# A change to a kernel

A Trainium2 kernel in raw Bass. Each change is traced through the code before it is run; then its result is given, and at the end why.

## The inputs

From the reference program:

~~~python
D_MODEL = 1024
BATCH = 1
SEQ = 256
DEPTH = 2
NORM_EPS = 1e-6
N_MOD = 6
Q_BLOCK = 128
NEG_INF = -1e30
SSD_HEADS = 16
SSD_HEAD_DIM = 64
SSD_INNER = SSD_HEADS * SSD_HEAD_DIM
SSD_STATE = 128
SSD_GROUPS = 2
SSD_CONV = 4
SSD_CONV_CH = SSD_INNER + 2 * SSD_GROUPS * SSD_STATE
SSD_CHUNK = 128
MLA_HEADS = 8
MLA_Q_RANK = 384
MLA_KV_RANK = 256
MLA_NOPE = 64
MLA_ROPE = 32
MLA_V = 64
ROPE_THETA = 10000.0
GLA_HEADS = 4
GLA_DK = 128
GLA_DV = 256
GLA_GATE_RANK = 16
GLA_GATE_NORM = 16.0
GLA_CHUNK = 64
NSA_HEADS = 8
NSA_GROUPS = 2
NSA_HEAD_DIM = 64
NSA_CMP_BLOCK = 32
NSA_CMP_STRIDE = 16
NSA_CMP_HIDDEN = 256
NSA_SEL_BLOCK = 64
NSA_N_SEL = 16
NSA_WINDOW = 512
NSA_FORCE = 1e4
FFN_HIDDEN = -(-8 * D_MODEL // (3 * 256)) * 256
L0_SIZES = (SSD_INNER, SSD_CONV_CH, SSD_HEADS, MLA_Q_RANK, MLA_KV_RANK, MLA_ROPE)
L0_IN = sum(L0_SIZES)
L0_CAT = SSD_INNER + MLA_HEADS * MLA_V
L1_IN = sum(L1_SIZES)
L1_CAT = GLA_HEADS * GLA_DV + NSA_HEADS * NSA_HEAD_DIM
DEPTH_2 = 1
def setup_inputs(seed=0):
    out = dict(first_inputs(seed))
    for name, value in second_inputs(seed + 1).items():
        if name != "x":
            out[name + "_2"] = value
    return out
def setup_inputs(seed=0):
    import zlib
    import numpy as np
    out = dict(_drawn_inputs(seed))
    spreads = {}
    factors = {'l0_conv_b': 5.803,
     'l0_d_skip': 2.888,
     'l0_q_a_norm_g': 8.0,
     'l0_kv_a_norm_g': 3.098,
     'l1_ada_b': 2.788,
     'l1_b_gk': 8.0,
     'l1_cmp_pos': 3.804,
     'norm_mix_g_2': 8.0,
     'gmlp_norm_g_2': 8.0,
     'norm_xa_g_2': 8.0,
     'norm_mem_g_2': 8.0,
     'norm_ffn_g_2': 47.104,
     'final_g_2': 32.277}
    for name, (base, spread) in spreads.items():
        noise = np.random.default_rng([zlib.crc32(name.encode()), seed]).standard_normal(out[name].shape)
        drawn = base * np.exp(spread * noise) if base else spread * noise
        out[name] = jnp.asarray(drawn.astype(out[name].dtype))
    for name, factor in factors.items():
        out[name] = (out[name] * factor).astype(out[name].dtype)
    return out
~~~

## The kernel

This version passes the check below. Parts that the changes do not touch are left out, as marked.

~~~python
from contextlib import ExitStack
import numpy as np
import concourse.bass as bass
from concourse import mybir
F32 = mybir.dt.float32
F32R = mybir.dt.float32r
I32 = mybir.dt.int32
U32 = mybir.dt.uint32
ALU = mybir.AluOpType
ACT = mybir.ActivationFunctionType
AX = mybir.AxisListType.X
T = 256
EPS = 1e-6
NEG = -1e30
# ... lines 15 to 31 left out
KC = [("ident", 128), ("ones", 128), ("tri", 128), ("iota", 128), ("cneg", 128), ("eps", 1), ("one", 1),
# ... lines 33 to 58 left out
    out, at = {}, 0
# ... lines 60 to 65 left out
        self.of, self.first = {}, True
# ... lines 67 to 71 left out
    def at(self, *key):
        return self.of.get(key, (None, 1)) if self.first else self.of[key]
# ... lines 74 to 80 left out
        self.last = (self.sem, self.n)
# ... lines 82 to 87 left out
    def then_inc(self, sem, n):
        return self
    def wait_ge(self, sem, n):
        return self
# ... lines 92 to 96 left out
class Banks:
    def __init__(self, counts, tiles):
        self.counts, self.tiles, self.of = counts, tiles, {}
    def begin(self):
        self.turn, self.order, self.holds = 0, ALL, {}
    def take(self, e, *key):
        b = self.order[self.turn % len(self.order)]
        self.turn += 1
        self.hold(e, b, *key)
        return self.tiles[b]
# ... lines 107 to 109 left out
        self.of[key], self.holds[b] = b, key
    def tile(self, *key):
        return self.tiles[self.of[key]] if key in self.of else self.tiles[0]
# ... lines 113 to 148 left out
class Weights:
    def __init__(self, counts, D, raw, whi, wlo, slots):
# ... lines 151 to 154 left out
        def ahead(keys):
# ... lines 156 to 177 left out
    def last(self, name, i, width=128):
        at = i * width
# ... lines 180 to 193 left out
    def tile(self, e, name, i, width=128):
        at = i * width
        j = self.last(name, i, width)
        if j != self.at_pe:
            self.at_pe = j
            self.at_slab = max(self.at_slab, self.slab_no[self.blocks[j][:2]])
            e.wait_ge(*self.counts.at("lo", j))
        _, hi, lo, _ = self.parts(j)
        c = at % BLK
        return hi[:, c:c + width], lo[:, c:c + width], j if c + width == hi.shape[1] else None
# ... lines 204 to 210 left out
class Memory:
    def __init__(self, sb):
# ... lines 213 to 220 left out
        self.rs_t, self.small = sb("rs_t", [128, 1024]), sb("small", [128, 64])
# ... lines 222 to 232 left out
        def kc(name, i=0, n=None, rows=128):
            o, w = kco[name]
            return self.kc_t[0:rows, o + i:o + i + (w if n is None else n)]
        self.pv, self.kc = pv, kc
        self.ident, self.ones, self.tri, self.iota = kc("ident"), kc("ones"), kc("tri"), kc("iota")
        self.places()
    def alloc(self, n, *dims):
        ap = self.arena[:, self.top:self.top + n]
        self.top += n
        assert self.top <= NARENA, self.top
        if len(dims) == 2:
            return ap.rearrange("p (a b) -> p a b", a=dims[0])
        if len(dims) == 3:
            return ap.rearrange("p (a b c) -> p a b c", a=dims[0], b=dims[1])
        return ap
    def places(self):
        alloc = self.alloc
# ... lines 250 to 265 left out
    def first_layer(self):
        alloc = self.alloc
# ... lines 268 to 282 left out
        self.cd, self.last, self.sm = alloc(2048, 16, 128), alloc(16), alloc(512, 4, 128)
# ... lines 284 to 287 left out
    def second_layer(self):
        alloc = self.alloc
        self.nq, self.kcd, self.vcd = alloc(1024, 4, T), alloc(512, 2, T), alloc(512, 2, T)
        self.ksw, self.vsw, self.ng = alloc(512, 2, T), alloc(512, 2, T), alloc(48, 2, 24)
# ... lines 292 to 304 left out
        self.w2, self.zb, self.hid = alloc(256, 4, 64), alloc(480, 16, 30), alloc(256)[0:30, :]
        self.hk, self.hv, self.hvx = alloc(64, 4, 16), alloc(64, 4, 16), alloc(256, 2, 128)
        self.kcm, self.vb = alloc(16), alloc(512, 8, 64)
        assert self.top <= m_cmp2
# ... lines 309 to 315 stand in the diff
        self.gnb, self.mem = alloc(512), alloc(2048, 2, 1024)
        self.mq, self.mk, self.vt2, self.u = alloc(1024, 4, T), alloc(1024, 4, T), alloc(1024, 2, 512), alloc(1024, 4, T)
        self.gmv, self.ga, self.gb = alloc(1024, 2, 512), alloc(2048, 8, T), alloc(2048, 8, T)
# ... lines 319 to 321 left out
        alloc = self.alloc
# ... lines 323 to 357 left out
def bc(ap, dims):
    return ap.to_broadcast(dims)
# ... lines 360 to 374 left out
        P = Done(counts, {s: sem(f"matmul_{s}") for s in STAGES})
        V = Done(counts, {s: sem(f"vector_{s}") for s in STAGES})
        A = Done(counts, {s: sem(f"scalar_{s}") for s in STAGES})
        G = Done(counts, {s: sem(f"gpsimd_{s}") for s in STAGES})
        landed = {name: sem(f"landed_{name}") for name in LOADS}
# ... lines 380 to 385 left out
        banks = Banks(counts, psum)
# ... lines 387 to 407 left out
class Net:
    def __init__(self, m, psum, pairs, counts, P, V, A, G, landed, ada_landed, spilled, kept, out_sent, W, banks, D,
                 spill_dram, out):
        self.m, self.psum, self.pairs, self.at, self.P, self.V, self.A, self.G = m, psum, pairs, counts.at, P, V, A, G
        self.landed, self.ada_landed, self.spilled, self.kept, self.out_sent = landed, ada_landed, spilled, kept, out_sent
        self.W, self.banks, self.D, self.spill_dram, self.out = W, banks, D, spill_dram, out
# ... lines 414 to 456 left out
        ps = self.banks.take(e, name, i)
# ... lines 458 to 469 left out
        ps = self.banks.take(e, name, i)
# ... lines 471 to 524 left out
    def pe_out(self, e, name, ks, xh, xl, first, last, nm, split=None, ada=True):
# ... lines 526 to 589 left out
        ps = self.banks.take(e, nm, "heads")
# ... lines 591 to 623 left out
        ps = self.banks.take(e, "dt_cs")
# ... lines 625 to 630 left out
        ps = self.banks.take(e, "decay", h0)
# ... lines 632 to 635 left out
    def pe_ssd(self, e):
# ... lines 637 to 661 left out
        self.banks.order = ROT
        e.wait_ge(*self.at("xdd"))
        e.wait_ge(*self.at("out", "b_tok"))
        for g in range(2):
            ps = self.banks.take(e, "state", g)
            e.matmul(ps[:, :], m.b_tok[:, g, :], m.xdd[:, g * 512:(g + 1) * 512], start=True, stop=True,
                     skip_group_check=True).then_inc(*self.P(("full", "state", g)))
        self.pe_queries(e, 1)
        for i in range(0, 8, 2):
# ... lines 671 to 676 left out
            for i2 in range(2):
                for hh in range(2):
                    h = 2 * (i + i2) + hh
                    o = ps[64 * hh:64 * hh + 64, i2 * 256:i2 * 256 + 256]
                    e.matmul(o[:, 0:128], m.xd[:, 0, 64 * h:64 * h + 64], m.E[:, 0, h, :], start=True, stop=True,
                             skip_group_check=True)
                    e.matmul(o[:, 128:256], m.xd[:, 1, 64 * h:64 * h + 64], m.E[:, 1, h, :], start=True, stop=False,
                             skip_group_check=True)
                    t = e.matmul(o[:, 128:256], m.st[:, 64 * h:64 * h + 64], m.cd[:, h, :], start=False, stop=True,
                                 skip_group_check=True)
            t.then_inc(*self.P(("full", "y", i)))
        self.banks.order = ALL
# ... lines 689 to 703 left out
    def pe_mla(self, e):
# ... lines 705 to 709 left out
        for tt in range(2):
            ps = self.banks.take(e, "w_kvv", tt)
            for k in range(2):
                t = e.matmul(ps[:, :], m.kva[:, k, tt * 128:(tt + 1) * 128], w[:, k, :], start=k == 0, stop=k == 1,
                             skip_group_check=True)
# ... lines 715 to 717 left out
        self.banks.order = ROT
# ... lines 719 to 721 left out
        for qt in range(2):
            nk = 128 * (qt + 1)
            def score(out, h):
                return e.matmul(out, m.qn[0:96, h, qt * 128:(qt + 1) * 128], m.kn[0:96, h, 0:nk], start=True, stop=True,
                                skip_group_check=True)
# ... lines 727 to 734 left out
        for qt in range(2):
# ... lines 736 to 754 left out
        m, nm = self.m, f"ffn{layer}_post"
# ... lines 756 to 769 left out
        self.banks.order = ALL
# ... lines 771 to 782 left out
    def pe_gla(self, e):
# ... lines 784 to 803 left out
        ps = self.banks.take(e, "w_ngate")
# ... lines 805 to 835 left out
        for h in range(4):
            if h == 3:
                self.pe_pieces(e, 1)
            ps = self.banks.take(e, "gla_o", h)
            for vv in range(2):
                cols = slice(h * 256 + vv * 128, h * 256 + vv * 128 + 128)
                for tt in range(2):
                    base = vv * 256 + tt * 128
                    e.matmul(ps[:, base:base + 128], m.gv[:, tt, cols], m.att[:, 4 * tt + h, :], start=True, stop=False,
                             skip_group_check=True)
                    for c in [c for c in (2 * tt, 2 * tt + 1) if c]:
                        t = e.matmul(ps[:, base + 64 * (c % 2):base + 64 * (c % 2) + 64],
                                     m.gst[:, c - 1, h, vv * 128:(vv + 1) * 128], m.X[:, h, c * 64:(c + 1) * 64],
                                     start=False, stop=True, skip_group_check=True)
            t.then_inc(*self.P(("full", "gla_o", h)))
        self.P.mark("end", "gla", "P")
    def pe_cmp_hidden(self, e, kind):
        m = self.m
        e.wait_ge(*self.at("windows", kind))
        ps = self.banks.take(e, "cmp_hidden", kind)
        for i in range(2):
            w = self.W.whole(e, "cmp_w1", 2 * kind + i).rearrange("p (k c) -> p k c", k=8)
            for k in range(8):
                t = e.matmul(ps[0:30, 0:256], m.zb[:, 8 * i + k, :], w[:, k, :], start=i == 0 and k == 0,
                             stop=i == 1 and k == 7, skip_group_check=True)
            t.then_inc(*self.P(("whole", "cmp_w1", 2 * kind + i), *([("full", "cmp_hidden", kind)] if i else [])))
    def pe_cmp_turn(self, e, kind):
        m = self.m
        e.wait_ge(*self.at("out", "cmp_hidden", kind))
        ps = self.banks.take(e, "cmp_turn", kind)
# ... lines 866 to 879 stand in the diff
        def score(out, s):
            r = 64 * (s % 2)
            return e.matmul(out, m.nq[r:r + 64, s // 2, qt * 128:(qt + 1) * 128], m.ksw[r:r + 64, br, 0:nk], start=True,
                            stop=True, skip_group_check=True)
        self.pe_scores(e, f"nsa{qt}{br}", 8, nk, score)
# ... lines 885 to 897 stand in the diff
                    for kt in range(qt + 1):
                        t = e.matmul(ps[64 * g:64 * g + 64, j * 128:(j + 1) * 128],
                                     m.vsw[:, kt, 128 * br + 64 * g:128 * br + 64 * g + 64],
                                     m.PT1[br][:, kt, 2 * j + g, :], start=False, stop=br == 1 and kt == qt,
                                     skip_group_check=True)
        if 1 in branches:
            t.then_inc(*self.P(("full", f"nsa{qt}", "heads")))
    def pe_nsa(self, e):
# ... lines 906 to 908 left out
        self.banks.order = ROT
# ... lines 910 to 913 left out
        ps = self.banks.take(e, "kcm")
        for g in range(2):
            for ht in range(2):
                t = e.matmul(ps[64 * g:64 * g + 64, 0:16], m.w2[:, ht, :], m.hk[:, 2 * ht + g, :], start=ht == 0, stop=ht == 1,
                             skip_group_check=True)
        t.then_inc(*self.P(("full", "kcm")))
        ps = self.banks.take(e, "vb")
# ... lines 921 to 928 stand in the diff
            for br in range(2):
# ... lines 930 to 948 stand in the diff
        self.pe_gate_rows(e, "mix1_post", 1, 2, 1, 4)
        self.pe_heads_split(e, "nsa")
        self.pe_out(e, "w_out1b", range(4), m.hH, m.hL, False, True, "mix1_post")
# ... lines 952 to 955 left out
        self.banks.order = ALL
# ... lines 957 to 962 left out
    def pe_gmlp(self, e):
        m = self.m
        e.wait_ge(*self.at("gmlp_v"))
        for i in range(0, 4, 2):
            ps = self.banks.take(e, "gmlp", i)
            for i2 in range(2):
                for gg in range(2):
                    g = 2 * (i + i2) + gg
                    for c in range(2):
                        t = e.matmul(ps[64 * gg:64 * gg + 64, i2 * 256 + c * 128:i2 * 256 + c * 128 + 128],
                                     m.gmv[:, c, 64 * g:64 * g + 64], m.ws[:, g, :], start=True, stop=True,
                                     skip_group_check=True)
# ... lines 975 to 980 left out
        for qt in range(2):
# ... lines 982 to 999 left out
        self.banks.order = ACC
# ... lines 1001 to 1004 left out
        self.banks.order = ROT
# ... lines 1006 to 1010 left out
    def pe_xa(self, e):
# ... lines 1012 to 1019 left out
        def score(out, s):
            qt, h = divmod(s, 4)
            return e.matmul(out, m.mk[:, h, qt * 128:(qt + 1) * 128], m.mq[:, h, :], start=True, stop=True,
                            skip_group_check=True)
# ... lines 1024 to 1027 left out
        for qt in range(2):
# ... lines 1029 to 1040 left out
        self.banks.order = ALL
# ... lines 1042 to 1053 left out
        ps = self.banks.take(e, "key_scores", i)
# ... lines 1055 to 1062 left out
        ps = self.banks.take(e, "expert", i)
# ... lines 1064 to 1087 left out
        ps = self.banks.take(e, "gates", n)
# ... lines 1089 to 1096 left out
        self.banks.order = ROT
# ... lines 1098 to 1129 left out
    def ve_cuts(self, e, name, last, width=128):
        self.cut_lo(e, self.V, self.W.last(name, last, width) + 2)
    def ve_ada(self, e):
        m, V = self.m, self.V
# ... lines 1134 to 1171 left out
    def ve_out(self, e, name, ks, ahead=2):
# ... lines 1173 to 1193 left out
    def ve_normed(self, e, nm, gains, shifts, out, H, L, first=None):
        m, V = self.m, self.V
        if shifts is None:
            if first:
                self.cut_lo(e, V, self.W.last(first, 0) + 1)
            for jj in range(4):
                ps = self.banks.tile(nm, "turned", jj)
                e.wait_ge(*self.at("hi", nm, 2 * jj + 1))
                for j in (2 * jj, 2 * jj + 1):
                    e.scalar_tensor_tensor(out=L[:, j, :], in0=ps[:, (j % 2) * 256:(j % 2) * 256 + T],
                                           scalar=gains[:, j:j + 1], in1=H[:, j, :].bitcast(F32), op0=ALU.mult,
                                           op1=ALU.subtract).then_inc(
# ... lines 1206 to 1213 left out
        def low(jj):
# ... lines 1215 to 1217 left out
            e.tensor_tensor(out=L[:, pair, :], in0=out[:, pair, :], in1=H[:, pair, :].bitcast(F32),
                            op=ALU.subtract).then_inc(*V(("lo", nm, 2 * jj), ("lo", nm, 2 * jj + 1)))
# ... lines 1220 to 1228 left out
        m, V = self.m, self.V
# ... lines 1230 to 1234 left out
        m, V = self.m, self.V
# ... lines 1236 to 1239 left out
        m, V = self.m, self.V
# ... lines 1241 to 1245 left out
    def ve_update(self, e, nm, tt, half):
        m, V = self.m, self.V
# ... lines 1248 to 1250 left out
        e.scalar_tensor_tensor(out=m.x[:, tt, sl], in0=m.upd[:, tt, sl], scalar=m.small[:, 58 + tt:59 + tt],
# ... lines 1252 to 1268 left out
        m, V = self.m, self.V
# ... lines 1270 to 1273 left out
    def ve_sum(self, e, post, norm, ahead=None):
        self.ve_add_x(e, post, 0, 0)
        self.ve_add_x(e, post, 0, 1)
        if ahead is not None:
            self.cut_lo(e, self.V, ahead - 1)
        self.ve_add_x(e, post, 1, 0)
        self.ve_eps(e, norm, 0, 48)
        self.ve_unit(e, norm, 0, self.m.x)
        self.ve_add_x(e, post, 1, 1)
        if ahead is not None:
# ... lines 1284 to 1290 stand in the diff
        for g, hs in enumerate(groups):
            src = self.banks.tile(nm, "score", g)[:, 0:n * nk].rearrange("p (a k) -> p a k", a=n)
            e.wait_ge(*self.at("full", nm, "score", g))
            if bias is None:
                i = e.tensor_scalar(out=St[:, hs, 0:nk], in0=src, scalar1=scale, scalar2=None, op0=ALU.mult)
            else:
                i = e.scalar_tensor_tensor(out=St[:, hs, 0:nk], in0=src, scalar=scale, in1=bias(hs, n), op0=ALU.mult,
                                           op1=ALU.add)
            i.then_inc(*V(("out", nm, "score", g)))
# ... lines 1300 to 1305 stand in the diff
            sums = m.small[:, 8 + hs.start:8 + hs.stop:2]
            e.wait_ge(*self.at("exp", nm, g))
            e.reciprocal(sums, sums).then_inc(*V())
            if gate is not None:
                e.wait_ge(*V.last)
                e.tensor_tensor(out=sums, in0=sums, in1=gate[:, hs], op=ALU.mult).then_inc(*V())
            e.wait_ge(*V.last)
            for h in range(hs.start, hs.stop, 2):
                keys = [("prob", nm, g)] if h + 2 >= hs.stop else []
                e.tensor_scalar(out=St[:, h, 0:nk], in0=St[:, h, 0:nk], scalar1=m.small[:, 8 + h:9 + h], scalar2=None,
                                op0=ALU.mult).then_inc(*V(*keys))
    def ve_turn(self, e, nm, nh, nk, PT):
        for h0 in range(4, nh, 8):
# ... lines 1319 to 1322 left out
    def ve_bank_split(self, e, nm, H, L, qt):
        src = self.banks.tile(nm, "heads")[:, :].rearrange("p (a q) -> p a q", a=4)
        h, l_ = (x[:, 0:4, qt * 128:(qt + 1) * 128] for x in (H, L))
        e.wait_ge(*self.at("hi", nm, "heads"))
        e.tensor_tensor(out=l_, in0=src, in1=h.bitcast(F32), op=ALU.subtract).then_inc(*self.V(("out", nm, "heads")))
    def ve_pro(self, e):
        m, V = self.m, self.V
# ... lines 1330 to 1335 left out
        e.tensor_scalar(out=m.ang, in0=m.pos, scalar1=m.kc("inv"), scalar2=None, op0=ALU.mult).then_inc(*V())
# ... lines 1337 to 1339 left out
        e.tensor_scalar(out=m.kk, in0=m.kk, scalar1=MAGIC, scalar2=None, op0=ALU.subtract).then_inc(*V())
# ... lines 1341 to 1381 left out
        e.tensor_scalar(out=m.sinT, in0=m.sinT, scalar1=m.kc("sgn"), scalar2=None, op0=ALU.mult).then_inc(*V(("sin_signed",)))
# ... lines 1383 to 1389 left out
    def ve_proj0(self, e):
        m, V = self.m, self.V
# ... lines 1392 to 1401 left out
        e.tensor_scalar(out=m.dtx, in0=m.dt, scalar1=m.small[0:16, 0:1], scalar2=-1.0, op0=ALU.mult, op1=ALU.mult).then_inc(
# ... lines 1403 to 1433 left out
        ps = self.banks.tile("dt_cs")
# ... lines 1435 to 1438 left out
        m, V = self.m, self.V
# ... lines 1440 to 1448 left out
        m, V = self.m, self.V
# ... lines 1450 to 1490 left out
    def ve_mla(self, e):
        m, V = self.m, self.V
# ... lines 1493 to 1510 left out
        for qt in range(2):
            nk = 128 * (qt + 1)
            self.ve_scores(e, f"mla{qt}", 8, nk, 96.0 ** -0.5,
                           lambda hs, n: bc(m.cb0[:, 256 - nk:256].unsqueeze(1), [128, n, nk]), m.St0,
                           ahead=self.W.last("w_out0a", 8 * qt + 1, 512) + 2)
# ... lines 1516 to 1527 left out
        m, V = self.m, self.V
# ... lines 1529 to 1554 left out
        m, V = self.m, self.V
# ... lines 1556 to 1584 left out
    def ve_gla(self, e):
        m, V = self.m, self.V
# ... lines 1587 to 1596 left out
        for lev in range(7):
            if lev < 6:
# ... lines 1599 to 1601 left out
                e.tensor_tensor(out=d4[:, :, 0, :], in0=ref, in1=b4[:, :, 0, :], op=ALU.subtract).then_inc(*V())
                e.tensor_tensor(out=d4[:, :, 1, :], in0=b4[:, :, 1, :], in1=ref, op=ALU.subtract).then_inc(
                    *V(("exponents", lev)))
            else:
                e.tensor_tensor(out=d5, in0=bc(b5[:, :, 63:64], [128, 16, 64]), in1=b5, op=ALU.subtract).then_inc(
                    *V(("exponents", lev)))
            for tt in range(2):
# ... lines 1609 to 1611 left out
                e.tensor_tensor(out=dst, in0=src, in1=bc(m.lm[:, lev, :].unsqueeze(1), [128, 4, 128]), op=ALU.mult).then_inc(
# ... lines 1613 to 1636 left out
        e.tensor_scalar(out=m.ng, in0=m.ng, scalar1=0.5, scalar2=0.5, op0=ALU.mult, op1=ALU.add).then_inc(*V(("gated", "V")))
# ... lines 1638 to 1662 left out
    def ve_windows(self, e, kind):
        m, V = self.m, self.V
        src, dst = ((m.kcd, m.hk), (m.vcd, m.hv))[kind]
# ... lines 1666 to 1671 left out
        for g in range(2):
            win = bass.AP(src.tensor, src[:, g, 0:1].offset, [src.ap[0], [2, 16], [16, 15]])
            e.tensor_tensor(out=m.zb[:, :, 15 * g:15 * g + 15], in0=win, in1=bc(m.pv("cmp_pos").unsqueeze(2), [128, 16, 15]),
                            op=ALU.add).then_inc(*V(*([("windows", kind)] if g else [])))
    def ve_cmp_turn(self, e, kind):
        m, V = self.m, self.V
# ... lines 1678 to 1682 left out
    def ve_nsa(self, e):
        m, V = self.m, self.V
# ... lines 1685 to 1695 left out
                                   op0=ALU.mult, op1=ALU.mult).then_inc(*V(("o_normed", j)))
        e.wait_ge(*self.at("gg_silu"))
        for j in range(8):
            e.wait_ge(*self.at("o_normed", j))
# ... lines 1700 to 1759 stand in the diff
        self.ve_normed(e, "mix2", m.pv("g_mix2"), None, None, m.hH, m.hL, "w_mqk")
        for eng in "PAG":
            e.wait_ge(*self.at("end", "ffn1", eng))
        for name in ("cos2", "sin2"):
# ... lines 1764 to 1774 left out
        e.tensor_copy(m.cb2[:, 128:256], m.kc("cneg")).then_inc(*V())
        e.wait_ge(self.landed["gmlp_ws"], 16)
        e.wait_ge(self.landed["gmlp_g"], 16)
        e.tensor_tensor(out=m.ws, in0=m.ws, in1=bc(m.tri.unsqueeze(1), [128, 8, 128]), op=ALU.mult).then_inc(*V())
        e.wait_ge(*self.at("rstd", "gmlp"))
        for tt in range(2):
            e.scalar_tensor_tensor(out=m.gmv[:, tt, :], in0=m.gmv[:, tt, :], scalar=m.small[:, 32 + tt:33 + tt], in1=m.gnb,
                                   op0=ALU.mult, op1=ALU.mult).then_inc(*V(*([("gmlp_v",)] if tt else [])))
    def ve_rope(self, e, which, part):
        m, V = self.m, self.V
# ... lines 1785 to 1789 left out
        for r in ((0, 32, 64), (96,))[part]:
            r2 = r ^ 32
            e.tensor_tensor(out=m.rot2[r2:r2 + 32, :, :], in0=x[r:r + 32, :, :],
                            in1=bc(m.sin2[r:r + 32, :].unsqueeze(1), [32, 4, T]), op=ALU.mult).then_inc(
                                *V(("turned_by", which, r)))
        if part:
            for r in (0, 32, 64, 96):
                e.wait_ge(*self.at("turned_by", which, r))
            e.tensor_tensor(out=x, in0=x, in1=bc(m.cos2.unsqueeze(1), [128, 4, T]), op=ALU.mult).then_inc(*V())
            e.wait_ge(*V.last)
            e.tensor_tensor(out=x, in0=x, in1=m.rot2, op=ALU.add).then_inc(*V(("moba_rope", which)))
    def ve_gmlp(self, e):
        m, V = self.m, self.V
        for name in ("gmlp_bs0", "gmlp_bs1"):
            e.wait_ge(self.landed[name], 16)
        for i in range(0, 4, 2):
            ps = self.banks.tile("gmlp", i)
            e.wait_ge(*self.at("full", "gmlp", i))
            for i2 in range(2):
                e.tensor_tensor(out=m.gz[:, i + i2, :].rearrange("p (c l) -> p c l", c=2),
                                in0=ps[:, i2 * 256:i2 * 256 + 256].rearrange("p (c l) -> p c l", c=2),
                                in1=bc(m.bsb[:, i + i2, :].unsqueeze(1), [128, 2, 128]), op=ALU.add).then_inc(
# ... lines 1812 to 1816 left out
        e.tensor_tensor(out=m.cL[:, 4:8, :], in0=m.gz, in1=m.cH[:, 4:8, :].bitcast(F32), op=ALU.subtract).then_inc(
            *V(("lo", "gmlp")))
    def ve_moba(self, e):
        m, V = self.m, self.V
        for qt in range(2):
# ... lines 1822 to 1848 left out
        for i in range(4):
# ... lines 1850 to 1859 left out
            e.scalar_tensor_tensor(out=m.hL[:, s, :], in0=m.ga[:, s, :], scalar=0.5, in1=m.hH[:, s, :].bitcast(F32),
                                   op0=ALU.mult, op1=ALU.subtract).then_inc(
# ... lines 1862 to 1869 left out
        m, V = self.m, self.V
# ... lines 1871 to 1881 left out
        for qt in range(2):
# ... lines 1883 to 1887 left out
        V = self.V
        for n, (val, idx, src, rest) in enumerate(rows):
            wait(n)
            e.max(out=val[:, 0:8], in_=src).then_inc(*V((nm, n, "max8")))
        for n, (val, idx, src, rest) in enumerate(rows):
# ... lines 1893 to 1895 left out
        for val, idx, src, rest in rows:
            e.max_index(out=idx[:, 0:8], in_max=val[:, 0:8], in_values=src).then_inc(*V())
        for n, (val, idx, src, rest) in enumerate(rows):
            e.wait_ge(*self.at(nm, n, "rest"))
            e.max(out=val[:, 8:16], in_=rest).then_inc(*V((nm, n, "max16")))
        for n, (val, idx, src, rest) in enumerate(rows):
            e.wait_ge(*self.at(nm, n, "max16"))
            e.max_index(out=idx[:, 8:16], in_max=val[:, 8:16], in_values=rest).then_inc(*V())
    def ve_route(self, e):
        m, V = self.m, self.V
# ... lines 1906 to 1925 left out
        sm = m.small[:, 40:56]
# ... lines 1927 to 1940 left out
        m, V = self.m, self.V
# ... lines 1942 to 1945 left out
        m, V = self.m, self.V
# ... lines 1947 to 1957 left out
    def ve_unpack(self, e):
        m, V = self.m, self.V
# ... lines 1960 to 1996 left out
        sm = m.small[:, 40:56]
# ... lines 1998 to 2005 left out
        m, V = self.m, self.V
# ... lines 2007 to 2018 left out
        m, V = self.m, self.V
# ... lines 2020 to 2030 left out
        m, V = self.m, self.V
        s = i % 2
        src = m.ge_t[i] if i < NST else m.co[:, s, :]
# ... lines 2034 to 2054 left out
        m, V = self.m, self.V
# ... lines 2056 to 2092 left out
    def se_cuts(self, e, name, last, width=128):
# ... lines 2094 to 2105 left out
    def se_out(self, e, name, ks, ahead=2):
# ... lines 2107 to 2128 left out
        m, A = self.m, self.A
# ... lines 2130 to 2132 left out
        e.activation(ms, ms, ACT.Ln, bias=m.small[:, at + tt:at + tt + 1], scale=1.0).then_inc(*A())
        e.wait_ge(*A.last)
        e.activation(ms, ms, ACT.Exp, scale=-0.5).then_inc(*A(("root", nm, tt)))
# ... lines 2136 to 2138 left out
    def se_x_square(self, e, nm, src, tt, half, at=48):
# ... lines 2140 to 2155 left out
    def se_norm(self, e, nm, src, at=48, ahead=None, first=None):
# ... lines 2157 to 2169 left out
    def se_normed(self, e, nm, gains, shifts, out, H, first=None):
        m, A = self.m, self.A
        for jj in range(4):
# ... lines 2173 to 2184 left out
            if shifts is not None and jj in SHIFTED_BY_ACT:
                for j in (2 * jj, 2 * jj + 1):
                    e.activation(out[:, j, :], ps[:, (j % 2) * 256:(j % 2) * 256 + T], ACT.Identity,
                                 bias=shifts[:, j:j + 1], scale=gains[:, j:j + 1]).then_inc(
# ... lines 2189 to 2218 left out
        m, A = self.m, self.A
# ... lines 2220 to 2237 left out
        e.activation(m.cosT, m.pos, ACT.Sin, scale=1.0).then_inc(*A())
        e.activation(m.sinT, m.ang, ACT.Sin, scale=1.0).then_inc(*A(("sin",)))
        e.wait_ge(*self.at("sin_signed"))
    def se_proj0(self, e):
        m, A = self.m, self.A
# ... lines 2243 to 2251 left out
        e.activation(m.dte, m.dtx, ACT.Abs, scale=1.0).then_inc(*A())
        e.wait_ge(*A.last)
        e.activation(m.dte, m.dte, ACT.Exp, scale=-1.0).then_inc(*A())
        e.wait_ge(*A.last)
        e.activation(m.dte, m.dte, ACT.Ln, bias=m.kc("one", rows=16), scale=1.0).then_inc(*A())
# ... lines 2257 to 2273 left out
        m, A = self.m, self.A
# ... lines 2275 to 2299 left out
        m, A = self.m, self.A
# ... lines 2301 to 2328 left out
        for qt in range(2):
# ... lines 2330 to 2342 left out
    def se_ffn(self, e, layer):
        m, A = self.m, self.A
# ... lines 2345 to 2349 left out
        for i in range(11):
# ... lines 2351 to 2361 left out
            e.activation(m.cH[:, s, :], m.act[:, s, :], ACT.Copy, scale=1.0).then_inc(*A(("hi", f"act{layer}", i)))
# ... lines 2363 to 2368 left out
    def se_mix1(self, e):
        m, A = self.m, self.A
# ... lines 2371 to 2376 left out
        for i in range(4):
            self.se_linear(e, "w_gqk", i, 8, 2, (m.gq, m.gk)[i // 2][:, 2 * (i % 2):2 * (i % 2) + 2, :],
                           scale=1.0 if i // 2 else 128.0 ** -0.5)
            if i == 0:
# ... lines 2381 to 2384 left out
                e.activation(m.bcum, m.bcum, ACT.Exp, scale=-1.0).then_inc(*A())
                self.se_cuts(e, "w_gqk", 31)
                e.wait_ge(*A.last)
                e.activation(m.bcum, m.bcum, ACT.Ln, bias=m.kc("one"), scale=1.0).then_inc(*A(("log_gate",)))
    def se_gla(self, e):
        m, A = self.m, self.A
        def ncd(i):
# ... lines 2392 to 2395 left out
            e.activation(dst[0:64, :, :], p[0:64, :, :], ACT.Copy, scale=1.0).then_inc(*A())
            e.activation(dst[64:128, :, 0:255], p[64:128, :, 1:256], ACT.Copy, scale=1.0).then_inc(*A(("out", "w_ncd", i)))
# ... lines 2398 to 2401 left out
        for lev in range(7):
            e.wait_ge(*self.at("exponents", lev))
            e.activation(m.Dl, m.Dl, ACT.Exp, scale=1.0).then_inc(*A(("decays", lev)))
            if lev == 6:
                e.activation(m.el.rearrange("p h c -> p (h c)"), m.bcum.rearrange("p h (c l) -> p (h c) l", l=64)[:, :, 63],
                             ACT.Exp, scale=1.0).then_inc(*A())
                e.wait_ge(*self.at("full", "level", 6, 1))
                e.activation(m.X, m.bcum, ACT.Exp, scale=1.0).then_inc(*A(("decay_to",)))
# ... lines 2410 to 2415 left out
        for tt in range(2):
            e.wait_ge(*self.at("full", "kdt", tt))
            e.activation(m.kdt[:, 4 * tt:4 * tt + 4, :], self.banks.tile("kdt", tt)[:, :].rearrange("p (a l) -> p a l", a=4),
                         ACT.Copy, scale=1.0).then_inc(*A(("out", "kdt", tt)))
        self.se_cmp_hidden(e, 0)
        e.activation(m.gg, m.gg, ACT.Silu, scale=1.0).then_inc(*A(("gg_silu",)))
        self.se_linear(e, "w_nq", 1, 8, 2, m.nq[:, 2:4, :])
        self.se_cmp_hidden(e, 1)
        for h in range(4):
            e.wait_ge(*self.at("full", "gla_o", h))
            e.activation(m.o[:, 2 * h:2 * h + 2, :], self.banks.tile("gla_o", h)[:, :].rearrange("p (a t) -> p a t", a=2),
                         ACT.Copy, scale=1.0).then_inc(*A(("out", "gla_o", h)))
# ... lines 2428 to 2432 left out
        m, A = self.m, self.A
# ... lines 2434 to 2438 left out
    def se_nsa(self, e):
        m, A = self.m, self.A
# ... lines 2441 to 2444 left out
        e.wait_ge(*self.at("full", "kcm"))
        e.activation(m.kcm, self.banks.tile("kcm")[:, 0:16], ACT.Copy, scale=1.0).then_inc(*A(("out", "kcm")))
        for j in range(8):
            e.wait_ge(*self.at("normed", "gla", j))
            e.activation(m.cH[:, j, :], m.o[:, j, :], ACT.Copy, scale=1.0).then_inc(*A(("hi", "gla", j)))
        for eng in "PV":
# ... lines 2451 to 2463 stand in the diff
        self.se_bank_split(e, "nsa1", m.hH, 1)
        self.se_rows(e, "mix1_post", m.rs_t)
        self.se_out(e, "w_out1b", range(4), 1)
        self.se_junction(e, "mix1_post", "ffn1", "w_gate1")
    def se_mix2(self, e):
        m, A = self.m, self.A
# ... lines 2470 to 2479 left out
        gsq = m.small[:, 32:34]
        e.wait_ge(*A.last)
        for tt in range(2):
            e.activation(m.tmp[:, 2 * tt:2 * tt + 2, :].rearrange("p a t -> p (a t)"), m.gmv[:, tt, :], ACT.Square, scale=1.0,
                         accum_out=m.small[:, 32 + tt:33 + tt]).then_inc(*A())
        e.preload_act_table_set(LOG_SET)
        e.wait_ge(*A.last)
        e.activation(gsq, gsq, ACT.Ln, bias=m.kc("eps"), scale=1.0 / 512.0).then_inc(*A())
        e.wait_ge(*A.last)
        e.activation(gsq, gsq, ACT.Exp, scale=-0.5).then_inc(*A(("rstd", "gmlp")))
    def se_moba(self, e):
        m, A = self.m, self.A
        for qt in range(2):
# ... lines 2493 to 2500 left out
            if qt == 0:
                e.wait_ge(*self.at("gmlp"))
                e.activation(m.cH[:, 4:8, :], m.gz, ACT.Copy, scale=1.0).then_inc(*A(("hi", "gmlp")))
# ... lines 2504 to 2516 left out
        for i in range(4):
# ... lines 2518 to 2524 left out
            e.activation(m.hH[:, s, :], m.ga[:, s, :], ACT.Copy, scale=0.5).then_inc(
# ... lines 2526 to 2531 left out
        m, A = self.m, self.A
# ... lines 2533 to 2545 left out
        for qt in range(2):
# ... lines 2547 to 2550 left out
    def se_route(self, e):
        m, A = self.m, self.A
# ... lines 2553 to 2560 left out
        for i in range(STEP0):
            self.se_expert_down(e, i)
            if i in (5, 6):
                w = i - 5
                e.wait_ge(*self.at("key_places"))
                e.activation(m.pick8[w].rearrange("p (h k) j -> p h k j", k=16),
                             bc(m.i16.rearrange("p (h w) k -> p h w k", w=2)[:, :, w, 0:8].unsqueeze(2), [128, 16, 16, 8]),
                             ACT.Copy, scale=1.0).then_inc(*A(("key_places_copied", w)))
# ... lines 2569 to 2587 left out
        m, A = self.m, self.A
# ... lines 2589 to 2600 left out
        m, A = self.m, self.A
# ... lines 2602 to 2617 left out
    def ge_cuts(self, e, name, last, width=128):
# ... lines 2619 to 2848 left out
def constants():
# ... lines 2850 to 2858 left out
    kc = np.concatenate([np.asarray(c[n], np.float32).reshape(128, w) for n, w in KC], 1)
# ... lines 2860 to 2870 left out
    alibi = np.where(dist[:, :, None, :] >= 0, -slopes[slot][None, None, :, None] * dist[:, :, None, :], NEG)
    dc = (qpos[:, :, None] - (np.arange(16) * 16 + 31)[None, None, :]).astype(np.float32)
    ok = (dc >= 0) & (np.arange(16) < 15)[None, None, :]
    cbias = np.where(ok[:, :, None, :], -slopes[slot][None, None, :, None] * dc[:, :, None, :], NEG)
    cmask = np.broadcast_to(ok[:, :, None, :], cbias.shape)
# ... lines 2876 to 2883 left out
def layout(I):
# ... lines 2885 to 2922 left out
    gq, gk, gv, glr, gg, nq, nkv, ngate = np.split(w, np.cumsum([512, 512, 1024, 16, 1024, 512, 768]), 1)
# ... lines 2924 to 2927 left out
    kc, vc, ks, vs, kw, vw = np.split(nkv, 6, 1)
# ... lines 2929 to 2974 left out
~~~

## The check

Each version is built for the chip and then run in the instruction-level simulator with its race detector on. The run must end, and the outputs must be finite and agree with the reference within bounds. A version can fail by a data race, a semaphore race, a deadlock, NaN or inf, wrong values, a read of memory that it has not written, or a refusal by the build. The simulator fills memory that was never written with NaN and refuses most reads of bytes that still belong to an earlier tile.

## Change 1, to the kernel above

~~~diff
--- before.py
+++ after.py
@@ -309,7 +309,7 @@
         self.top = m_nsa
         self.ab, self.cbias, self.cmask = alloc(4096, 2, 8, T), alloc(256, 2, 8, 16), alloc(256, 2, 8, 16)
         self.St1, self.PT1 = alloc(2048, 8, T), [alloc(2048, 2, 8, 128) for _ in range(2)]
-        self.pc, self.pct = alloc(128, 8, 16), alloc(128)
+        self.pc, self.pct = alloc(256, 2, 8, 16), alloc(256)
     def second_block(self):
         alloc = self.alloc
         self.cos2, self.sin2, self.ws, self.bsb = alloc(T), alloc(T), alloc(1024, 8, 128), alloc(512, 4, 128)
@@ -866,14 +866,17 @@
         for ht in range(2):
             t = e.transpose(ps[:, ht * 30:ht * 30 + 30], m.hid[:, ht * 128:(ht + 1) * 128], m.kc("ident", 0, 30, 30))
         t.then_inc(*self.P(("full", "cmp_turn", kind)))
-    def pe_cmp_scores(self, e, qt):
-        m = self.m
-        for g in range(2):
-            ps = self.banks.take(e, "cmp_scores", qt, g)
-            for j in range(4):
-                t = e.matmul(ps[:, 16 * j:16 * j + 16], m.nq[64 * g:64 * g + 64, j, qt * 128:(qt + 1) * 128],
-                             m.kcm[64 * g:64 * g + 64, :], start=True, stop=True, skip_group_check=True)
-            t.then_inc(*self.P(("full", "cmp_scores", qt, g)))
+    def pe_cmp_scores(self, e):
+        m = self.m
+        e.wait_ge(*self.at("out", "kcm"))
+        ps = self.banks.take(e, "cmp_scores")
+        for qt in range(2):
+            for h in range(8):
+                j, g = h // 2, h % 2
+                t = e.matmul(ps[:, 128 * qt + 16 * h:128 * qt + 16 * h + 16],
+                             m.nq[64 * g:64 * g + 64, j, qt * 128:(qt + 1) * 128], m.kcm[64 * g:64 * g + 64, :],
+                             start=True, stop=True, skip_group_check=True)
+        t.then_inc(*self.P(("full", "cmp_scores")))
     def pe_nsa_scores(self, e, qt, br):
         m = self.m
         nk = 128 * (qt + 1)
@@ -885,13 +888,14 @@
     def pe_nsa_heads(self, e, qt, branches):
         m = self.m
         if 0 in branches:
-            e.wait_ge(*self.at("out", "pct", qt))
+            e.wait_ge(*self.at("out", "pct"))
         for br in branches:
             self.pe_turned(e, f"nsa{qt}{br}", 8, 128 * (qt + 1))
         ps = self.banks.take(e, f"nsa{qt}", "heads") if 0 in branches else self.banks.tile(f"nsa{qt}", "heads")
         for j in range(4):
             if 0 in branches:
-                e.matmul(ps[:, j * 128:(j + 1) * 128], m.vb[:, 2 * j:2 * j + 2, :].rearrange("p a d -> p (a d)"), m.pct,
+                e.matmul(ps[:, j * 128:(j + 1) * 128], m.vb[:, 2 * j:2 * j + 2, :].rearrange("p a d -> p (a d)"),
+                         m.pct[:, qt * 128:(qt + 1) * 128],
                          start=j == 0, stop=False, skip_group_check=True)
             for g in range(2):
                 for br in branches:
@@ -921,8 +925,6 @@
         for ht in range(2):
             t = e.matmul(ps[:, 0:64], m.hvx[:, ht, :], m.w2[:, 2 + ht, :], start=ht == 0, stop=ht == 1, skip_group_check=True)
         t.then_inc(*self.P(("full", "vb")))
-        e.wait_ge(*self.at("out", "kcm"))
-        self.pe_cmp_scores(e, 0)
         self.pe_nsa_scores(e, 0, 0)
         for qt in range(2):
             nk = 128 * (qt + 1)
@@ -930,19 +932,20 @@
                 at = 4 * qt + 2 * br
                 self.pe_out(e, "w_out1a", range(at, at + 2), m.cH, m.cL, at == 0, False, "mix1_post", "gla", ada=False)
                 if (qt, br) == (1, 0):
+                    e.wait_ge(*self.at("cmp_probs"))
+                    ps = self.banks.take(e, "pct")
+                    for t in range(2):
+                        i = e.transpose(ps[:, t * 128:(t + 1) * 128], m.pc[:, t, :, :].rearrange("p a n -> p (a n)"), m.ident)
+                    i.then_inc(*self.P(("full", "pct")))
                     self.pe_nsa_heads(e, 0, (0, 1))
                 elif (qt, br) == (1, 1):
                     self.pe_nsa_heads(e, 1, (0,))
                     self.banks.order = [b for b in ROT if b != self.banks.of["nsa1", "heads"]]
                 self.pe_turn(e, f"nsa{qt}{br}", 8, nk, m.St1)
                 if br == 0:
-                    e.wait_ge(*self.at("cmp_probs", qt))
-                    ps = self.banks.take(e, "pct", qt)
-                    e.transpose(ps[:, 0:128], m.pc.rearrange("p a n -> p (a n)"), m.ident).then_inc(
-                        *self.P(("full", "pct", qt)))
                     self.pe_nsa_scores(e, qt, 1)
                 elif qt == 0:
-                    self.pe_cmp_scores(e, 1)
+                    self.pe_cmp_scores(e)
                     self.pe_nsa_scores(e, 1, 0)
         self.pe_nsa_heads(e, 1, (1,))
         self.banks.order = ROT
@@ -1284,7 +1287,7 @@
             self.cut_lo(e, self.V, ahead)
         self.ve_eps(e, norm, 1, 48)
         self.ve_unit(e, norm, 1, self.m.x)
-    def ve_scores(self, e, nm, nh, nk, scale, bias, St, gate=None, ahead=None):
+    def ve_scores(self, e, nm, nh, nk, scale, bias, St, gate=None, ahead=None, between=None):
         m, V = self.m, self.V
         n, groups = head_groups(nh, nk)
         e.wait_ge(*V.last)
@@ -1300,6 +1303,8 @@
             e.wait_ge(*V.last)
             e.tensor_reduce(out=m.small[:, hs], in_=St[:, hs, 0:nk], axis=AX, op=ALU.max, negate=True).then_inc(
                 *V(("top", nm, g)))
+        if between is not None:
+            between()
         if ahead is not None:
             self.cut_lo(e, V, ahead)
         for g, hs in enumerate(groups):
@@ -1700,60 +1705,56 @@
             e.tensor_tensor(out=m.o[:, j, :], in0=m.o[:, j, :], in1=m.gg[:, j, :], op=ALU.mult).then_inc(
                 *V(("normed", "gla", j)))
         self.ve_linear_tok(e, "w_nvs", 0, 8, ada=False)
-        e.wait_ge(*self.at("full", "vb"))
-        e.tensor_tensor(out=m.vb, in0=bc(self.banks.tile("vb")[:, 0:64].unsqueeze(1), [128, 8, 64]),
-                        in1=bc(m.kc("ind").unsqueeze(2), [128, 8, 64]), op=ALU.mult).then_inc(*V(("out", "vb")))
         for eng in "PA":
             e.wait_ge(*self.at("end", "gla", eng))
-        for name in ("cbias", "cmask"):
+        for name in ("cbias", "cmask", "alibi"):
             e.wait_ge(self.landed[name], 16)
+        def values():
+            e.wait_ge(*self.at("full", "vb"))
+            e.tensor_tensor(out=m.vb, in0=bc(self.banks.tile("vb")[:, 0:64].unsqueeze(1), [128, 8, 64]),
+                            in1=bc(m.kc("ind").unsqueeze(2), [128, 8, 64]), op=ALU.mult).then_inc(*V(("out", "vb")))
         for qt in range(2):
             nk = 128 * (qt + 1)
-            for g in range(2):
-                src = self.banks.tile("cmp_scores", qt, g)[:, 0:64].rearrange("p (a n) -> p a n", a=4)
-                e.wait_ge(*self.at("full", "cmp_scores", qt, g))
-                if qt:
-                    e.wait_ge(*self.at("full", "pct", 0))
-                e.scalar_tensor_tensor(out=m.pc[:, g:8:2, :], in0=src, scalar=0.125, in1=m.cbias[:, qt, g:8:2, :],
-                                       op0=ALU.mult, op1=ALU.add).then_inc(*V(("out", "cmp_scores", qt, g)))
-            mx, sm = m.small[:, 16:24], m.small[:, 24:32]
-            e.wait_ge(*V.last)
-            e.tensor_reduce(out=mx, in_=m.pc, axis=AX, op=ALU.max, negate=False).then_inc(*V())
-            e.wait_ge(*V.last)
-            e.tensor_tensor(out=m.pc, in0=m.pc, in1=bc(mx.unsqueeze(2), [128, 8, 16]), op=ALU.subtract).then_inc(
-                *V(("cmp_shifted", qt)))
-            e.wait_ge(*self.at("cmp_exp", qt))
-            e.tensor_tensor(out=m.pc, in0=m.pc, in1=m.cmask[:, qt, :, :], op=ALU.mult).then_inc(*V())
-            e.wait_ge(*V.last)
-            e.tensor_reduce(out=sm, in_=m.pc, axis=AX, op=ALU.add, negate=False).then_inc(*V())
-            e.wait_ge(*V.last)
-            e.tensor_scalar(out=sm, in0=sm, scalar1=1e-30, scalar2=None, op0=ALU.max).then_inc(*V())
-            e.wait_ge(*V.last)
-            e.reciprocal(sm, sm).then_inc(*V())
-            e.wait_ge(*V.last)
-            e.tensor_tensor(out=sm, in0=sm, in1=m.ng[:, qt, 0:8], op=ALU.mult).then_inc(*V())
-            e.wait_ge(*V.last)
-            e.tensor_tensor(out=m.pc, in0=m.pc, in1=bc(sm.unsqueeze(2), [128, 8, 16]), op=ALU.mult).then_inc(
-                *V(("cmp_probs", qt)))
-            if qt == 0:
-                e.wait_ge(self.landed["alibi"], 16)
+            if qt:
+                self.ve_cmp_softmax(e)
             for br in range(2):
                 at = 4 * qt + 2 * br
                 self.ve_scores(e, f"nsa{qt}{br}", 8, nk, 0.125, lambda hs, n: m.ab[:, qt, hs, 0:nk], m.St1,
-                               gate=m.ng[:, qt, 8 + 8 * br:16 + 8 * br],
+                               gate=m.ng[:, qt, 8 + 8 * br:16 + 8 * br], between=None if qt or br else values,
                                ahead=self.W.last("w_out1a", 2 * at + 1, 512) + 2)
                 if (qt, br) == (1, 0):
                     self.ve_bank_split(e, "nsa0", m.hH, m.hL, 0)
                 self.ve_out_by_rows(e, "w_out1a", range(at, at + 2), ada=False)
                 self.ve_turn(e, f"nsa{qt}{br}", 8, nk, m.PT1[br])
-                if br == 0:
-                    e.wait_ge(*self.at("full", "pct", qt))
-                    e.tensor_copy(m.pct, self.banks.tile("pct", qt)[:, 0:128]).then_inc(*V(("out", "pct", qt)))
         self.ve_bank_split(e, "nsa1", m.hH, m.hL, 1)
         self.ve_gate_rows(e, "mix1_post", 1, 2, "g_mix_post1")
         self.ve_gains(e, 1, 4, "g_ffn_pre1")
         self.ve_out(e, "w_out1b", range(4), 1)
         self.ve_junction(e, "mix1_post", "ffn1")
+    def ve_cmp_softmax(self, e):
+        m, V = self.m, self.V
+        mx, sm = (m.small[:, c:c + 16].rearrange("p (t h) -> p t h", t=2) for c in (16, 32))
+        e.wait_ge(*self.at("full", "cmp_scores"))
+        e.scalar_tensor_tensor(out=m.pc, in0=self.banks.tile("cmp_scores")[:, 0:256].rearrange("p (t h n) -> p t h n", t=2, h=8),
+                               scalar=0.125, in1=m.cbias, op0=ALU.mult, op1=ALU.add).then_inc(*V(("out", "cmp_scores")))
+        e.wait_ge(*V.last)
+        e.tensor_reduce(out=mx, in_=m.pc, axis=AX, op=ALU.max, negate=False).then_inc(*V())
+        e.wait_ge(*V.last)
+        e.tensor_tensor(out=m.pc, in0=m.pc, in1=bc(mx.unsqueeze(3), [128, 2, 8, 16]), op=ALU.subtract).then_inc(
+            *V(("cmp_shifted",)))
+        e.wait_ge(*self.at("cmp_exp"))
+        e.tensor_tensor(out=m.pc, in0=m.pc, in1=m.cmask, op=ALU.mult).then_inc(*V())
+        e.wait_ge(*V.last)
+        e.tensor_reduce(out=sm, in_=m.pc, axis=AX, op=ALU.add, negate=False).then_inc(*V())
+        e.wait_ge(*V.last)
+        e.tensor_scalar(out=sm, in0=sm, scalar1=1e-30, scalar2=None, op0=ALU.max).then_inc(*V())
+        e.wait_ge(*V.last)
+        e.reciprocal(sm, sm).then_inc(*V())
+        e.wait_ge(*V.last)
+        e.tensor_tensor(out=sm, in0=sm, in1=m.ng[:, :, 0:8], op=ALU.mult).then_inc(*V())
+        e.wait_ge(*V.last)
+        e.tensor_tensor(out=m.pc, in0=m.pc, in1=bc(sm.unsqueeze(3), [128, 2, 8, 16]), op=ALU.mult).then_inc(
+            *V(("cmp_probs",)))
     def ve_mix2(self, e):
         m, V = self.m, self.V
         V.mark("end", "ffn1", "V")
@@ -2451,13 +2452,16 @@
             e.wait_ge(*self.at("end", "gla", eng))
         for qt in range(2):
             nk = 128 * (qt + 1)
-            e.wait_ge(*self.at("cmp_shifted", qt))
-            e.activation(m.pc, m.pc, ACT.Exp, scale=1.0).then_inc(*A(("cmp_exp", qt)))
+            if qt:
+                e.wait_ge(*self.at("cmp_shifted"))
+                e.activation(m.pc, m.pc, ACT.Exp, scale=1.0).then_inc(*A(("cmp_exp",)))
             for br in range(2):
                 at = 4 * qt + 2 * br
                 self.cut_hi(e, self.W.last("w_out1a", 2 * at + 1, 512) + 2)
                 self.se_scores(e, f"nsa{qt}{br}", 8, nk, m.St1)
                 if (qt, br) == (1, 0):
+                    e.wait_ge(*self.at("full", "pct"))
+                    e.activation(m.pct, self.banks.tile("pct")[:, 0:256], ACT.Copy, scale=1.0).then_inc(*A(("out", "pct")))
                     self.se_bank_split(e, "nsa0", m.hH, 0)
                 self.se_out(e, "w_out1a", range(at, at + 2))
                 self.se_turn(e, f"nsa{qt}{br}", 8, nk, m.PT1[br])
~~~

### Trace

1. The hunks, in order.
- 309: `pc` becomes [128, 2, 8, 16] and `pct` 256 columns, 128 floats more each.
- 866: `pe_cmp_scores` takes one bank, key `("cmp_scores",)`, and issues 16 matmuls at columns `128 * qt + 16 * h`, operands from partitions 0..63 or 64..127. The wait on `("out", "kcm")` moves inside.
- 888: `pe_nsa_heads` waits on `("out", "pct")` and reads `pct[:, qt * 128:(qt + 1) * 128]`.
- 925: the early `kcm` wait and the first `pe_cmp_scores` call go.
- 932: two transposes into one `pct` bank at (1, 0); the per-`qt` transposes go; `pe_cmp_scores(e)` runs at (0, 1).
- 1287, 1303: `ve_scores` gains a `between` hook after the max reductions.
- 1705: the `vb` evacuation becomes `values()`, run at (0, 0); `alibi` is waited for early; the new `ve_cmp_softmax` runs at `qt = 1`, with `mx = small[:, 16:32]`, `sm = small[:, 32:48]`; VectorE's `pct` copy goes.
- 2452: ScalarE does one `Exp` at `qt = 1` and the `pct` copy at (1, 0).

2. The old `pe_cmp_scores`. It took `ps = self.banks.take(e, "cmp_scores", qt, g)` inside `for g in range(2)`. All four matmuls of one bank read `m.nq[64 * g:64 * g + 64, ...]` and `m.kcm[64 * g:64 * g + 64, :]` with the same `g`. One bank saw one operand start partition.

3. The new `pe_cmp_scores`, run by hand, with `j, g = h // 2, h % 2`:
- qt 0, h 0: j 0, g 0, operands on partitions 0..63, output columns 0..15.
- qt 0, h 1: j 0, g 1, partitions 64..127, columns 16..31.
- qt 0, h 2: j 1, g 0, partitions 0..63, columns 32..47.
- qt 1, h 0: partitions 0..63, columns 128..143.
- qt 1, h 7: j 3, g 1, partitions 64..127, columns 240..255.

The highest column is 255, 1 KiB into a 2 KiB bank. The stationary operand is [64, 128], so every output covers all 128 partitions, four quadrants.

4. Do the values land where the reader expects? The old write was `m.pc[:, g:8:2, :]` from source index `j`, that is slot `2j + g`. The new slot is `h = 2j + g`, and the read `"p (t h n) -> p t h n", t=2, h=8` gives column `128t + 16h + n`. The layouts agree with `cbias` [2, 8, 16]. Each matmul has `start=True, stop=True`; a later start clears written-bits only, the earlier data stays, and nothing accumulates.

5. Are consecutive matmuls into that bank kept apart? The Trainium skill, "TensorE: Matmul & The Clock Gate", states that the row tile follows from the partition where the two operands start in SBUF, and that matmuls in distinct row groups run concurrently, starting a few nanoseconds apart. Here h 0 uses the row tile at partition 0 and h 1 the row tile at partition 64. The Trainium skill, "PSUM — Partial Sum Buffer", states that different row tiles may not access one bank at the same time, that software has to synchronise them, and that two such writes of one tiling mode into one bank and quadrant raise the collision error from four fp32 columns upward. These outputs have 16 columns, share the bank and share all four quadrants.

6. Does any line separate them? The inner loop holds only `e.matmul`. The one increment is `t.then_inc(*self.P(("full", "cmp_scores")))` after the last matmul, and the only waits, on `("out", "kcm")` and inside `take`, come before the first. In-order start and completion does not stop two neighbours from overlapping. `skip_group_check=True` adds no ordering. The pair h 0, h 1 therefore writes one bank from two row tiles with nothing between, and so do all 15 neighbouring pairs. This is a PSUM bank conflict fixed by program order. The other printed matmuls that share a bank across `64 * g`, such as `"kcm"`, move the output partitions, the column tile, with operands starting at one partition; that is a different case. How `pe_scores` groups `r = 64 * (s % 2)` over banks is left out.

7. Earlier events: `values()`. `vb` is full before `pe_nsa_scores(e, 0, 0)`, so its wait can be met when VectorE arrives. The bank stays held while TensorE takes score banks for `nsa00`. Could a take land on the `vb` bank before VectorE reaches `between()`, which follows all `nsa00` score evacuations? That would be a cycle. With `nk = 128` and 8 heads the scores total 1024 floats, two banks' worth at least, taken on the turns after `vb`. `ROT`, `head_groups` and `hold` are left out, so the cycle cannot be shown.

8. The chain after the scores. VectorE waits on `("full", "cmp_scores")`, writes all of `pc`, reduces, subtracts, marks `cmp_shifted`. ScalarE waits on it, marks `cmp_exp`; VectorE waits on that. Each dependent VectorE step has `e.wait_ge(*V.last)` in front. TensorE at (1, 0) waits on `cmp_probs`, which needs only `pe_cmp_scores`, already issued at (0, 1), and ScalarE's `Exp`.

9. The `pct` copy. ScalarE runs `se_scores("nsa10")`, then waits on `("full", "pct")`. The `nsa10` scores were issued at the end of (0, 1). TensorE reaches the transposes after `pe_out` for `range(4, 6)`; `cut_hi` precedes `se_scores` and `cut_lo` precedes VectorE's `ve_bank_split`, so the weights arrive without `pct`. The body of `pe_out` is left out. `("out", "pct")` precedes both readers, columns 0..127 at (1, 0) and 128..255 at (1, 1). Both transposes use 128-partition fp32 operands into disjoint columns. ScalarE reading PSUM into SBUF is legal.

10. `small`. The printed softmax sums use columns 8..15 and the maxima 0..7; 16..31 was this block's range before. Columns 32..47 are new here; their printed other users are `se_mix2` and `ve_mix2` (32, 33) and the routing code (40..55), in later stages. `mx` and `sm` are written before they are read.

11. Operands and space. The 4-D patterns have three free dimensions. `scalar_tensor_tensor` takes one PSUM input. Whether the builder accepts these ranks, or needs merged dimensions, is not printed; `pc`, the PSUM view and `cbias` are contiguous. The arena grows by 1 KiB per partition against `NARENA`, whose total cannot be formed.

12. Weighing. The conflict of steps 5 and 6 is present on every schedule and is met at iteration (0, 1), before the softmax, the transposes and the `pct` copy. Ahead of it stand only possibilities that rest on unprinted lines: an arena or operand refusal at build, or a bank cycle around `vb`. The semaphore chain and layouts close. The forecast is a failure by PSUM bank conflict between row tiles in `pe_cmp_scores`, reported as a data race.

Verdict before the run: it fails with a data race (chance of passing: 13 in 100).

### Result

The version failed with a data race.

~~~text
PsumBankConflict: PSUM bank conflict (core 0): PE WRITE(ps5) and the earlier PE WRITE(ps5) both use PSUM bank 5, partitions 0-31, and nothing orders them: the earlier instruction is PE instruction #3672 and engine PE is only synchronized with PE instructions through #3639. PSUM collision: two Tensor Engine matmuls from different row tiles (stationary operands at SBUF partitions 0 and 64, tiling mode 64x128) write the same PSUM bank quadrant (partitions 0-127 and 0-127) without ordering. The PE array runs different row tiles of one tiling mode concurrently; on trn2 this is NRT error 1004 (PSUM_COLLISION) at 4 or more fp32 columns per matmul and silently wrong sums at 1-2 columns.
Prior Instruction I-4323 :  PE Matmult wait:S[vector_nsa]>=49 out=[dt.float32@ps5_set:[[512, 128], [1, 16]]] in=[dt.float32@arena_set+9104:[[26368, 64], [1, 16]], dt.float32@arena_set+4608:[[26368, 64], [1, 128]]] start_tensor_calc=True stop_tensor_calc=True tile_size=(64, 128) tile_position=(0, 0) 
Current Instruction I-4324 :  PE Matmult out=[dt.float32@ps5_set+16:[[512, 128], [1, 16]]] in=[dt.float32@arena_set+1696656:[[26368, 64], [1, 16]], dt.float32@arena_set+1692160:[[26368, 64], [1, 128]]] start_tensor_calc=True stop_tensor_calc=True tile_size=(64, 128) tile_position=(64, 0) 
~~~

## Trying a fix

Steps 5 and 6 found it: I-4323 and I-4324 are the first two heads of `pe_cmp_scores`, tile positions (0, 0) and (64, 0), both in ps5. A repair must give each `g` its own bank; waits between alternating heads would serialise all 16 matmuls.

~~~diff
--- before.py
+++ after.py
@@ -870,12 +870,12 @@
         m = self.m
         e.wait_ge(*self.at("out", "kcm"))
-        ps = self.banks.take(e, "cmp_scores")
-        for qt in range(2):
-            for h in range(8):
-                j, g = h // 2, h % 2
-                t = e.matmul(ps[:, 128 * qt + 16 * h:128 * qt + 16 * h + 16],
-                             m.nq[64 * g:64 * g + 64, j, qt * 128:(qt + 1) * 128], m.kcm[64 * g:64 * g + 64, :],
-                             start=True, stop=True, skip_group_check=True)
-        t.then_inc(*self.P(("full", "cmp_scores")))
+        for g in range(2):
+            ps = self.banks.take(e, "cmp_scores", g)
+            for qt in range(2):
+                for j in range(4):
+                    t = e.matmul(ps[:, 64 * qt + 16 * j:64 * qt + 16 * j + 16],
+                                 m.nq[64 * g:64 * g + 64, j, qt * 128:(qt + 1) * 128], m.kcm[64 * g:64 * g + 64, :],
+                                 start=True, stop=True, skip_group_check=True)
+            t.then_inc(*self.P(("full", "cmp_scores", g)))
     def pe_nsa_scores(self, e, qt, br):
         m = self.m
@@ -1735,7 +1735,10 @@
         m, V = self.m, self.V
         mx, sm = (m.small[:, c:c + 16].rearrange("p (t h) -> p t h", t=2) for c in (16, 32))
-        e.wait_ge(*self.at("full", "cmp_scores"))
-        e.scalar_tensor_tensor(out=m.pc, in0=self.banks.tile("cmp_scores")[:, 0:256].rearrange("p (t h n) -> p t h n", t=2, h=8),
-                               scalar=0.125, in1=m.cbias, op0=ALU.mult, op1=ALU.add).then_inc(*V(("out", "cmp_scores")))
+        pc, cbias = (x.rearrange("p t h n -> p (t h) n") for x in (m.pc, m.cbias))
+        for g in range(2):
+            src = self.banks.tile("cmp_scores", g)[:, 0:128].rearrange("p (a n) -> p a n", a=8)
+            e.wait_ge(*self.at("full", "cmp_scores", g))
+            e.scalar_tensor_tensor(out=pc[:, g:16:2, :], in0=src, scalar=0.125, in1=cbias[:, g:16:2, :], op0=ALU.mult,
+                                   op1=ALU.add).then_inc(*V(("out", "cmp_scores", g)))
         e.wait_ge(*V.last)
         e.tensor_reduce(out=mx, in_=m.pc, axis=AX, op=ALU.max, negate=False).then_inc(*V())
~~~

Each score bank now sees one row tile. Source index 4t + j meets merged slot 8t + 2j + g in `pc` and `cbias`, so values stay in place. The extra take shifts the bank rotation; VectorE evacuates both banks before the `nsa10` scores, so no cycle shows. What remains is a fault hidden behind the first: `small` columns 32 to 47, the larger `pc`, or the `pct` handover. These weigh moderately. Chance of passing: 82 in 100.

The patched version passed the check.

The run confirms that one bank per `g` removes the conflict and that the merged slots `g:16:2` give right values in the simulator; the patched version was not run on a chip. The patch cures the fault and adds no wait between the heads of one `g`. It gives up the single bank and the single score read: two takes, two marks and two VectorE evacuations, against four of each before the change. The two hunks were tested only together. The text before the patch goes too far in saying that a repair must give each `g` its own bank: with all eight matmuls of `g` 0 issued before the eight of `g` 1, one semaphore wait between the two groups would order them in a single bank. That form was not run.

## Why change 1 failed

The rule stands in the Trainium skill, "PSUM — Partial Sum Buffer": different row tiles of one tiling mode must not write one bank and quadrant without synchronisation, even at disjoint columns. Before the change `take(e, "cmp_scores", qt, g)` protected these lines, since each bank held matmuls of one `g` only. A chip would be harmed too: the same page reports error 1004 from 4 fp32 columns per matmul, and these write 16.

The trace in hindsight. The forecast was right, and steps 5 and 6 decided it. The run reached the simulator and this matmul pair, so the arena and operand doubts of step 11 did not stop it, and the `vb` bank cycle of step 7 did not hold it up before that point; both rested on left-out lines. Steps 8 to 10 concern mostly what comes after the failure, and step 9 rested on the left-out `pe_out`. The patched version keeps `values()`, the `pct` path and the `small` columns, and its pass settles them for the simulator. Its score read differs, with merged dimensions and one read per `g`, so the single 4-D read passed the build but was never executed.

To carry over. When a change packs several matmuls into one PSUM bank, compare the SBUF start partitions of their operands: matmuls from different row tiles (here 0 and 64) of one tiling mode that write the same bank and quadrant need separate banks, or a wait or an explicit drain between them, even at disjoint columns.
